# A change to a kernel

A Trainium2 kernel in Tile. Each change is traced through the code before it is run; then its result is given, and at the end why.

## The inputs

From the reference program:

~~~python
D_MODEL = 1024
BATCH = 1
SEQ = 1024
DEPTH = 1
CHUNK = 64
N_MIXERS = 2
SB_HEADS = 16
SB_HEAD_DIM = D_MODEL // SB_HEADS
Q_BLOCK = 128
LRU_WIDTH = D_MODEL
LRU_BLOCKS = 16
LRU_BLOCK_W = LRU_WIDTH // LRU_BLOCKS
LRU_C = 8.0
CONV_W = 4
D_FF = 2816
NORM_EPS = 1e-6
kernel_name = "macaron_stickbreak_rglru_hybrid"
_drawn_inputs = setup_inputs
def setup_inputs(seed: int = 0) -> dict:
    key = jax.random.key(seed)
    keys = iter(jax.random.split(key, 40))
    def normal(shape, scale):
        return jax.random.normal(next(keys), shape, jnp.float32) * scale
    def gain(n):
        return 1.0 + normal((n,), 0.02)
    def lam_init(n):
        a_c = jax.random.uniform(next(keys), (n,), jnp.float32, 0.9, 0.999)
        a = a_c ** (1.0 / LRU_C)
        return jnp.log(a) - jnp.log1p(-a)
    d, f, w = D_MODEL, D_FF, LRU_WIDTH
    p = {}
    p["x"] = normal((BATCH, SEQ, d), 1.0)
    p["l0_ff1_norm"] = gain(d)
    p["l0_ff1_w_in"] = normal((d, 2 * f), d ** -0.5)
    p["l0_ff1_w_out"] = normal((f, d), f ** -0.5)
    p["l0_mix_norm"] = gain(d)
    p["l0_sb_w_qkv"] = normal((d, 3 * SB_HEADS * SB_HEAD_DIM), d ** -0.5)
    p["l0_sb_q_norm"] = gain(SB_HEAD_DIM)
    p["l0_sb_k_norm"] = gain(SB_HEAD_DIM)
    p["l0_sb_w_o"] = normal((SB_HEADS * SB_HEAD_DIM, d), d ** -0.5)
    p["l0_ff2_norm"] = gain(d)
    p["l0_ff2_w_in"] = normal((d, 2 * f), d ** -0.5)
    p["l0_ff2_w_out"] = normal((f, d), f ** -0.5)
    p["l1_ff1_norm"] = gain(d)
    p["l1_ff1_w_in"] = normal((d, 2 * f), d ** -0.5)
    p["l1_ff1_w_out"] = normal((f, d), f ** -0.5)
    p["l1_mix_norm"] = gain(d)
    p["l1_lru_w_in"] = normal((d, 2 * w), d ** -0.5)
    p["l1_lru_conv_w"] = normal((CONV_W, w), CONV_W ** -0.5)
    p["l1_lru_conv_b"] = normal((w,), 0.01)
    p["l1_lru_w_r"] = normal((LRU_BLOCKS, LRU_BLOCK_W, LRU_BLOCK_W), LRU_BLOCK_W ** -0.5)
    p["l1_lru_b_r"] = normal((w,), 0.01)
    p["l1_lru_w_i"] = normal((LRU_BLOCKS, LRU_BLOCK_W, LRU_BLOCK_W), LRU_BLOCK_W ** -0.5)
    p["l1_lru_b_i"] = normal((w,), 0.01)
    p["l1_lru_lambda"] = lam_init(w)
    p["l1_lru_w_o"] = normal((w, d), w ** -0.5)
    p["l1_ff2_norm"] = gain(d)
    p["l1_ff2_w_in"] = normal((d, 2 * f), d ** -0.5)
    p["l1_ff2_w_out"] = normal((f, d), f ** -0.5)
    return p
def setup_inputs(seed=0):
    import zlib
    import numpy as np
    out = dict(_drawn_inputs(seed))
    spreads = {}
    factors = {'l0_ff1_norm': 5.878,
     'l0_mix_norm': 4.449,
     'l0_sb_q_norm': 8.0,
     'l0_sb_k_norm': 8.0,
     'l0_ff2_norm': 8.0}
    for name, (base, spread) in spreads.items():
        noise = np.random.default_rng([zlib.crc32(name.encode()), seed]).standard_normal(out[name].shape)
        drawn = base * np.exp(spread * noise) if base else spread * noise
        out[name] = __import__('jax').numpy.asarray(drawn.astype(out[name].dtype))
    for name, factor in factors.items():
        out[name] = (out[name] * factor).astype(out[name].dtype)
    return out
~~~

## The kernel

This version passes the check below. Parts that the changes do not touch are left out, as marked.

~~~python
from contextlib import ExitStack, contextmanager, nullcontext
from functools import partial
import concourse.bass as bass
import concourse.tile as tile
from concourse import mybir
from concourse._compat import with_exitstack
from concourse.masks import make_identity
F32 = mybir.dt.float32
F32R = mybir.dt.float32r
I32 = mybir.dt.int32
AF = mybir.ActivationFunctionType
ALU = mybir.AluOpType
AX = mybir.AxisListType
PSUM = bass.MemoryType.PSUM
P = 128
T = 1024
D = 1024
F = 2816
H = 16
DH = 64
NT = T // P
KD = D // P
NJ = F // P
NP = H // 2
EPS = 1e-6
NHALF = 512
ORDER = (4, 5, 6, 7, 0, 1, 2, 3)
BANKS = {"bz": 3, "bq": 2, "bt": 2, "bo": 1, "ka": 2, "kc": 2, "kb": 4, "ma": 4, "mb": 4}
ON_POOL = {"wo0", "wo1", "wo2"}
PARTS = {"a": 10.0, "b": 14.0, "c": 21.0, "d": 16.0}
PAIR = sum(PARTS.values())
UNITS = {"a": (1, 1), "b": (0, 0), "c": (1, 0), "d": (0, 1)}
BEFORE = {"a": (0, 1), "b": (1, 1), "c": (0, 0), "d": (1, 0)}
FILLS = {"a": 4, "b": 6, "c": 8, "d": 6}
LOADS = (("c", 14.0), ("c", 15.0), ("d", 9.0), ("d", 10.0))
SHARES = (
# ... lines 37 to 40 left out
TURN, APPLY = 4.0, 2.3
RAW = 6
RH = 4
H_TILES = 8
U_TILES = 18
PLACES = (9, 10, 11, 12, 8, 13, 14, 15, 4, 5, 6, 7, 3, 0, 2, 1)
IN_TURN = ("ka", "kc", "kb", "ma", "mb")
CHUNK = 256
NQ = NJ // 2
CHUNKS = ((0, 1), (2, 3), (4, 5), (6, 7), (8, 9), (10,))
SEVEN = (
    (5, "ma", True, (((0, 0), -1), ((0, 1), 1))),
    (1, "mb", True, (((0, 0), 1), ((1, 1), 1))),
    (4, "ma", True, (((1, 0), 1),)),
    (3, "mb", True, (((0, 1), 1), ((1, 1), 1))),
    (7, "ma", False, (((0, 0), 1),)),
    (2, "mb", True, (((1, 0), 1), ((1, 1), -1))),
    (6, "ma", True, (((1, 1), 1),)),
)
EARLY_CHUNKS = 3
BY_BLOCK = 3
SOON = 40
ON_POOL_H = {2: (1,), 6: (1, 3, 5)}
LATE = ((2, (0, 1)), (4, (2, 3)))
W_OF = {
    1: ((0, 0), (1, 1), "add"), 2: ((0, 0),), 3: ((0, 1), (1, 1), "subtract"), 4: ((1, 0), (0, 0), "subtract"),
    5: ((1, 1),), 6: ((0, 0), (0, 1), "add"), 7: ((1, 0), (1, 1), "add"),
}
H_OF = {
    1: ((0, 0), (1, 1), "add"), 2: ((0, 1), (1, 1), "add"), 3: ((0, 0),), 4: ((1, 1),), 5: ((0, 0), (1, 0), "add"),
    6: ((0, 1), (0, 0), "subtract"), 7: ((1, 0), (1, 1), "subtract"),
}
PROJECTION = ("wa", "wb", "wc", "wd", "x0", "we", "wf", "wg", "wh", "wi", "wj", "wk", "wl", "x1")
WO_FIRST = ("raw2", "raw3", "raw4", "raw5", "wa", "wd", "wb", "wc")
WO_SECOND = ("we", "wf", "wg", "wh", "wi", "wj", "wk", "wl")
EARLY = ("bq",)
ROUND = ("bq", "bt", "bq", "bt", "bo")
@with_exitstack
def macaron_kernel(ctx, tc, x, g1, w1_in, w1_out, gm, w_qkv, gq, gk, w_o, g2, w2_in, w2_out, out):
    nc = tc.nc
    act, dve, pool_e, pe, sp = nc.scalar, nc.vector, nc.gpsimd, nc.tensor, nc.sync
    cpool = ctx.enter_context(tc.tile_pool(name="cpool", bufs=1))
    dram = ctx.enter_context(tc.tile_pool(name="dram", bufs=1, space=bass.MemoryType.DRAM))
    turn = [0]
    place = {"u": 0, "rp": 0, "raw": 0, "rh": 0, "h": 0}
    def lane(name):
        return pool_e if name in ON_POOL else dve
    @contextmanager
    def pools(*names, side=None):
        with ExitStack() as s:
            yield {n: s.enter_context(tc.tile_pool(name=n, bufs=2, side=side, reuse_waits="tile")) for n in names}
    psum = []
    @contextmanager
    def banks(name):
        with tc.tile_pool(name=name, bufs=1, space=PSUM, reuse_waits="tile") as p:
            psum.append((p, {}))
            yield
            psum.pop()
    @contextmanager
    def as_at(mark):
        now = tc.cur_priority
        tc.cur_priority = mark
        yield
        tc.cur_priority = now
    @contextmanager
    def sooner(n):
        n = min(n, tc.cur_priority)
        tc.cur_priority -= n
        yield
        tc.cur_priority += n
    def bank(tag):
        p, used = psum[-1]
        if tag not in IN_TURN:
            return p.tile([P, NHALF], F32, name=tag, bufs=BANKS[tag])
        i = used[tag] = (used.get(tag, -1) + 1) % BANKS[tag]
        return p.tile([P, NHALF], F32, name=f"{tag}{i}", bufs=1)
    def lay_banks():
        p, _ = psum[-1]
        for tag, i in (("ma", 0), ("ma", 1), ("mb", 0), ("mb", 1), ("ma", 2), ("ma", 3), ("mb", 2), ("mb", 3)):
            p.tile([P, NHALF], F32, name=f"{tag}{i}", bufs=1)
    def any_bank(tags=ROUND):
        turn[0] += 1
        return bank(tags[turn[0] % len(tags)])
    below = cpool.tile([P, 16], F32, name="below")
    ident = cpool.tile([P, P], F32, name="ident")
    make_identity(nc, ident)
    xh = cpool.tile([P, KD, T], F32R, name="xh")
    xl = cpool.tile([P, KD, T], F32R, name="xl")
    above = cpool.tile([P, 104], F32, name="above")
    pool_e.memset(below, 0.0)
    pool_e.memset(above, 0.0)
    x_keep = [dram.tile([T, D], F32, name=f"x_keep{i}") for i in range(2)]
    o_keep = [dram.tile([NP * P, T], F32, name=f"o_keep{n}") for n in "hl"]
    def split(raw, hi, lo, engine=None):
        return (
            act.activation(hi, raw, AF.Copy).ins,
            (engine or dve).tensor_tensor(lo, raw, hi.bitcast(F32), op=ALU.subtract).ins,
        )
    def rsqrt(pool, ss, inv_n, y=None):
        shape = list(ss.shape)
        a, u = (pool.tile(shape, F32, name=f"rs_{n}", bufs=2 if y is None else 1) for n in "au")
        if y is None:
            y = pool.tile(shape, F32, name="rs_y")
            dve.tensor_scalar(a, ss, inv_n, EPS, op0=ALU.mult, op1=ALU.add)
        else:
            act.activation(a, ss, AF.Copy, scale=inv_n, bias=EPS)
        dve.tensor_scalar(y.bitcast(I32), a.bitcast(I32), -0.5, -550020641.0, op0=ALU.mult, op1=ALU.add)
        for _ in range(3):
            dve.scalar_tensor_tensor(out=u, in0=y, scalar=0.5, in1=a, op0=ALU.mult, op1=ALU.mult)
            dve.tensor_tensor(u, u, y, op=ALU.mult)
            dve.scalar_tensor_tensor(out=y, in0=u, scalar=1.5, in1=y, op0=ALU.subtract, op1=ALU.mult)
        return y
    def load_gain(pl, g):
        t = pl["xs"].tile([P, D], F32, name="gain", bufs=1)
        sp.dma_start(t, g.broadcast_to([P, D]))
        return t
    HALVES = [slice(c * NHALF, (c + 1) * NHALF) for c in range(2)]
    def rows(tb):
        return slice(tb * P, (tb + 1) * P)
    def squares(pl, row, tbs, ss, halves=(0, 1)):
        for i, tb in enumerate(tbs):
            for h in halves:
                junk = pl["hs"].tile([P, NHALF], F32, name="hs", bufs=1)
                act.activation(junk, row(tb, h), AF.Square, accum_out=ss[:, i, h : h + 1])
    def rates(pl, row, tbs, ss=None):
        n = len(tbs)
        if ss is None:
            ss = pl["xs"].tile([P, n, 2], F32, name="ss")
            squares(pl, row, tbs, ss)
        st = pl["xs"].tile([P, n], F32, name="st")
        dve.tensor_tensor(st, ss[:, :, 0], ss[:, :, 1], op=ALU.add)
        return rsqrt(pl["xs"], st, 1.0 / D)
    def norm(pl, row, tbs, gain, ss=None, r=None, behind=None):
        if r is None:
            r = rates(pl, row, tbs, ss)
        turns = []
        for i, tb in enumerate(tbs):
            xs = pl["xs"].tile([P, D], F32, name="xs")
            with tc.issue_after(behind) if behind is not None else nullcontext():
                for h in range(2):
                    dve.scalar_tensor_tensor(
                        out=xs[:, HALVES[h]], in0=row(tb, h), scalar=r[:, i : i + 1], in1=gain[:, HALVES[h]],
                        op0=ALU.mult, op1=ALU.mult,
                    )
            turns.append(partial(turned, xs, tb))
        return turns
    def turned(xs, tb, bk, tl=None):
        for d in range(2):
            tp = bank(bk)
            for k in range(4):
                pe.transpose(tp[:, k * P : (k + 1) * P], xs[:, (4 * d + k) * P : (4 * d + k + 1) * P], ident)
            dst = (slice(None), slice(4 * d, 4 * d + 4), slice(tb * P, (tb + 1) * P))
            tp = tp.rearrange("p (k c) -> p k c", c=P)
# ... lines 194 to 203 left out
            else:
                dve.tensor_tensor(t3, tp, t3, op=ALU.subtract)
                dve.tensor_tensor(t2, tp, t1, op=ALU.subtract)
                pool_e.tensor_tensor(t4, t4, t2, op=ALU.subtract)
    def mm3(dst, pairs, start=True, stop=True, onto=False):
        n = len(pairs)
        for i, ((ah, al), (bh, bl)) in enumerate(pairs):
            pe.matmul(dst, ah, bh, start=start and i == 0, stop=False, skip_group_check=onto)
            pe.matmul(dst, ah, bl, start=False, stop=False, skip_group_check=onto)
            pe.matmul(dst, al, bh, start=False, stop=stop and i == n - 1, skip_group_check=onto)
    def mixed(pl):
        return [pl[f"tl{i}"].tile([P, 4, NHALF], F32, name=f"tl{i}", bufs=1) for i in range(4)]
    def in_turn(pl, name, n, shape, dt):
        i = place[name] % n
        place[name] += 1
        return pl[f"{name}{i}"].tile(shape, dt, name=name, bufs=1)
    def raw_tile(pl):
        return in_turn(pl, "raw", RAW, [P, D], F32)
    def stream(pl, w_in, q, part):
        c0 = part * F + q * 2 * P
        halves = []
        for d in range(2):
            raw = raw_tile(pl).rearrange("p (k c) -> p k c", k=4)
            sp.dma_start(
                raw, w_in[d * NHALF : (d + 1) * NHALF, c0 : c0 + 2 * P].rearrange("(k p) c -> p k c", p=P)
            )
            halves.append(raw)
        return halves
    def columns(raw, j):
        return raw[:, :, j * P : (j + 1) * P]
    def operand_raw(pl, w_out, keep, m, c):
        qs = CHUNKS[c]
        n = len(qs)
        w_q = w_out.rearrange("(q j p) c -> p q j c", j=2, p=P)
        parts = []
        for j, h in W_OF[m][:2]:
            parts.append(raw_tile(pl).rearrange("p (q c) -> p q c", q=2)[:, :n])
            sp.dma_start(parts[-1], w_q[:, qs[0] : qs[0] + n, j, HALVES[h]])
        h = in_turn(pl, "rh", RH, [P, D], F32) if "rh0" in pl else raw_tile(pl)
        parts.append(h.rearrange("p (q c) -> p q c", q=2)[:, :n])
        sp.dma_start(parts[-1], keep[m][c])
        return parts
    def u_tile(pl):
        return in_turn(pl, "u", U_TILES, [P, 4, P], F32R)
    def small(pl, name):
        if name == "h":
            return in_turn(pl, "h", H_TILES, [P, NHALF], F32)
        return pl[name].tile([P, NHALF], F32, name=name, bufs={"s": 5, "sf": 4, "g": 5}[name])
    def unit(pl, src, engine, behind=None):
        hi, lo = u_tile(pl), u_tile(pl)
        if behind is not None:
            pool_e.tensor_tensor(lo[:, 0, 0:1], behind, behind, op=ALU.mult)
        split(src, hi, lo, engine)
        return hi, lo
    T0, T1 = HALVES[1], HALVES[0]
    def first_weights(pl, raws, behind=None, at=0):
        place["u"], place["h"] = at, at // 2 % H_TILES
        return {
            (j, part): [unit(pl, columns(raws[part][d], j), pool_e, behind) for d in range(2)]
            for part in range(2)
            for j in range(2)
        }
    def first_pair(pl, us, turns):
        hb = {}
        n = 0
        for t, c in ((0, T0), (1, T1)):
# ... lines 270 to 283 left out
            for j in range(2):
                h = small(pl, "h")
                g = pl[f"h{(place['h'] + 3) % H_TILES}"].tile([P, NHALF], F32, name="h", bufs=1)
                act.activation(g, ps[j, 0], AF.Silu)
                dve.tensor_tensor(h, ps[j, 1], g, op=ALU.mult)
                hb[j, t] = h
        return hb
    def ffn_in(pl, w_in, keep, tl, hb, right, last):
        def put(q, hb, behind=None):
            c = next(i for i, qs in enumerate(CHUNKS) if q in qs)
            for m in (3, 4, 1, 2, 6, 5, 7):
                of = H_OF[m]
                src = hb[of[0]]
                if len(of) == 3:
                    src = small(pl, "h")
                    if behind is not None:
                        dve.tensor_scalar(src[:, 0:1], behind, 1.0, None, op0=ALU.mult)
                    dve.tensor_tensor(src, hb[of[0]], hb[of[1]], op=getattr(ALU, of[2]))
                sp.dma_start(keep[m][c][:, q - CHUNKS[c][0], :], src)
        parts = []
        for i in (0, 1, 3):
            hi, lo = (pl[f"t{i}{n}"].tile([P, 4, NHALF], F32R, name=f"t{i}{n}", bufs=1) for n in "hl")
# ... lines 306 to 310 left out
        def quarter(d, c):
            return [(xh[:, 4 * d + k, c], xl[:, 4 * d + k, c]) for k in range(4)]
        b11, b21, b22 = quarter(0, T0), quarter(1, T0), quarter(1, T1)
        t1, t2, t4 = parts
        t3 = quarter(0, T1)
        def prepare(raw, behind=None):
            a11, a12, a21, a22 = (columns(raw[d], j) for j in range(2) for d in range(2))
            f = {}
            us = {}
            def mix(n, x, y, op):
                f[n] = small(pl, "sf").rearrange("p (k c) -> p k c", c=P)
                if behind is not None:
                    dve.tensor_scalar(f[n][:, 0, 0:1], behind, 1.0, None, op0=ALU.mult)
                dve.tensor_tensor(f[n], x, y, op=op)
# ... lines 325 to 328 left out
            us["a12"] = unit(pl, a12, pool_e)
            us["s2"] = unit(pl, f["s2"], pool_e)
            mix("s4", a12, f["s2"], ALU.subtract)
            us["s4"] = unit(pl, f["s4"], pool_e)
            mix("s3", a11, a21, ALU.subtract)
            us["s3"] = unit(pl, f["s3"], pool_e)
            us["a22"] = unit(pl, a22, pool_e)
            return us
        def product(b, w, xs, fresh):
            mm3(b, [((w[0][:, k], w[1][:, k]), xs[k]) for k in range(4)], start=fresh, onto=not fresh)
        def seven(us, result):
            def copy(b):
                s = small(pl, "s")
                act.activation(s, b, AF.Copy)
                return s
            def out(j, t, b, s):
                dve.tensor_tensor(result(j, t), b, s, op=ALU.add)
            a, c = bank("ka"), bank("kc")
            product(a, us["a11"], b11, True)
            s1 = copy(a)
            product(c, us["s1"], t1, True)
            s5 = copy(c)
            b = bank("kb")
            product(b, us["a12"], b21, True)
            out(0, 0, b, s1)
            product(a, us["s2"], t2, False)
            s2 = copy(a)
            product(c, us["s4"], b22, False)
            out(0, 1, c, s2)
            product(a, us["s3"], t3, False)
            s3 = copy(a)
            out(1, 1, a, s5)
            b = bank("kb")
            product(b, us["a22"], t4, True)
            out(1, 0, b, s3)
        more = ExitStack()
        pl = pl | more.enter_context(pools("sf", "s", "g", side="right"))
        before = hb
        for q in range(1, NQ):
            gs, hb = {}, {}
            def gate(j, t):
                gs[j, t] = small(pl, "g")
                return gs[j, t]
            def up(j, t):
                hb[j, t] = small(pl, "h")
                return hb[j, t]
# ... lines 375 to 382 left out
            if q == NQ - 1:
                last()
            seven(us, up)
            for k, h in hb.items():
                pool_e.tensor_tensor(h, h, gs[k], op=ALU.mult)
            put(q, hb)
        more.close()
    def ffn_out(pl, w_out, keep, x_from, ahead, at):
        place["rp"] = 0
        x_sb = [pl[f"x{h}"].tile([P, NT, NHALF], F32, name=f"x{h}", bufs=1) for h in range(2)]
        def room(n):
            i = PLACES[place["rp"] % len(PLACES)]
            place["rp"] += 1
            return pl[f"rp{i}"].tile([P, 2, NHALF], F32R, name="rp", bufs=1)[:, :n]
        def operands(m, c):
            n = len(CHUNKS[c])
            *w, h = ahead.pop((m, c), None) or operand_raw(pl, w_out, keep, m, c)
            if len(w) == 2:
                dve.tensor_tensor(w[0], w[0], w[1], op=getattr(ALU, W_OF[m][2]))
            wh, wl, hh, hl = (room(n) for _ in range(4))
            marks = *split(w[0], wh, wl, pool_e), *split(h, hh, hl, pool_e if c in ON_POOL_H.get(m, ()) else dve)
            return (wh, wl), (hh, hl), marks
        def load(th, h):
            for tb in range(4 * (1 - th), 4 * (1 - th) + 4):
                sp.dma_start(x_sb[h][:, tb, :], x_from[rows(tb), HALVES[h]])
        def finish_late(m, result, ops, part):
            c, ts = LATE[part]
            for t in ts:
                with tc.issue_after(ops[c][2][3]):
                    result(t)
            with tc.issue_after(ops[-1][2][0]), tc.issue_after(ops[-1][2][2]):
                at(x_sb, m, f"end {part}", ops)
        open_banks = {}
        loaded = set()
        for m, tag, fresh, goes in SEVEN:
            last = m == SEVEN[-1][0]
            late = m == SEVEN[-2][0]
            if fresh:
                open_banks[tag] = [bank(tag) for _ in range(4)]
            bs = open_banks[tag]
            ops = [operands(m, c) for c in range(len(CHUNKS))]
            for (th, h), _ in goes:
                if (th, h) not in loaded:
                    load(th, h)
                    loaded.add((th, h))
            def add(ts, cs):
                for c in cs:
                    (wh, wl), (hh, hl), _ = ops[c]
                    for i, q in enumerate(CHUNKS[c]):
                        for t in ts:
                            s = slice(t * P, (t + 1) * P)
                            mm3(
                                bs[t], [((hh[:, i, s], hl[:, i, s]), (wh[:, i], wl[:, i]))],
                                fresh and q == 0, q == NQ - 1, not fresh,
                            )
            def result(t, bs=bs, goes=goes):
                for (th, h), sign in goes:
                    xc = x_sb[h][:, 4 * (1 - th) + t, :]
                    dve.scalar_tensor_tensor(out=xc, in0=bs[t], scalar=0.5 * sign, in1=xc, op0=ALU.mult, op1=ALU.add)
            if last:
                late_result(ops, 0)
            n = len(CHUNKS) - BY_BLOCK if last else len(CHUNKS)
            for c in range(n):
                add(range(4), [c])
                at(x_sb, m, c, ops)
                if last and c == 0:
                    late_result(ops, 1)
            for t in range(4):
                add([t], range(n, len(CHUNKS)))
                if not late:
                    result(t)
                if last:
                    at(x_sb, m, f"block {t}", ops)
            if late:
                late_result = partial(finish_late, m, result)
            else:
                at(x_sb, m, "end", ops)
    def keeps(name):
        return {
            m: [dram.tile([P, len(qs), NHALF], F32, name=f"{name}_{m}_{c}") for c, qs in enumerate(CHUNKS)]
            for m in range(1, 8)
        }
    STREAM = (
# ... lines 466 to 468 left out
    SECOND = (*(f"rh{i}" for i in range(RH)), *(f"rp{i}" for i in range(len(PLACES))), "x0", "x1")
    RAWS = [f"raw{i}" for i in range(RAW)]
    MIXED = [f"tl{i}" for i in (0, 1, 3, 2)]
    SPLIT = [f"t{i}{n}" for i in (0, 1, 3) for n in "hl"]
    def early(pl, w_out, keep, ahead):
        for c in range(EARLY_CHUNKS):
            m = SEVEN[0][0]
            ahead[m, c] = operand_raw(pl, w_out, keep, m, c)
    keep = keeps("k1")
    pending = []
    with pools(*RAWS) as pr:
        ops = {}
        right = ExitStack()
        tl = mixed(right.enter_context(pools(*MIXED, side="right")))
        with banks("ps1"), pools(*STREAM) as pa:
            with pools("x") as px, pools("xs", "hs", side="right") as pl:
                rows_of = {}
                def load_x(tbs):
                    for tb in tbs:
                        rows_of[tb] = px["x"].tile([P, D], F32, name="x", bufs=NT)
                        sp.dma_start(rows_of[tb], x[rows(tb), :])
                def normed(tbs):
                    pending.extend(norm(pl, lambda tb, h: rows_of[tb][:, HALVES[h]], tbs, gain))
                def turn_rows(tbs):
                    while pending:
                        pending.pop(0)("kb", tl)
                    if tbs:
                        normed(tbs)
                load_x(ORDER[:2])
                gain = load_gain(pl, g1)
                ahead = [stream(pr, w1_in, 0, 0)]
                load_x(ORDER[2:4])
                ahead.append(stream(pr, w1_in, 0, 1))
                load_x(ORDER[4:])
                for tb in ORDER[:2]:
                    normed((tb,))
                us = first_weights(pa | pr, ahead, pending[1].args[0][:, D - 1 :])
                turn_rows(ORDER[2:4])
                at = {(0, 3): 4, (1, 1): 6, (2, 1): 8}
                hb = first_pair(
                    pa | pr, us, {w: lambda i=i: turn_rows(ORDER[i : i + 2]) for w, i in at.items()}
                )
            with pools(*SPLIT) as pt:
                ffn_in(pa | pr | pt, w1_in, keep, tl, hb, right, lambda: early(pr, w1_out, keep, ops))
        late, stores = [], []
        norms = ExitStack()
        pn = norms.enter_context(pools("xs", "hs", side="right"))
        with banks("ps2"), pools(*SECOND) as pl:
            lay_banks()
            gain_m = load_gain(pn, gm)
            half = pn["xs"].tile([P, 4, 2], F32, name="half", bufs=1)
            def at(x_sb, m, where, ops):
                def row(tb, h):
                    return x_sb[h][:, tb, :]
                def store(tbs, hs):
                    for tb in tbs:
                        for h in hs:
                            sp.dma_start(x_keep[0][rows(tb), HALVES[h]], row(tb, h))
                def turn_rows(bk, n):
                    for _ in range(n):
                        pending.pop(0)(bk)
                if (m, where) == (7, "end"):
                    pending.extend(norm(pn, row, (4, 5), gain_m))
                    store((4, 5, 6, 7), (0, 1))
                elif (m, where) == (2, 2):
                    turn_rows("ma", 2)
                elif (m, where) == (2, 3):
                    late.append(rates(pn, row, (6, 7)))
                elif (m, where) == (6, 0):
                    pending.extend(norm(pn, row, (6, 7), gain_m, r=late.pop(), behind=ops[4][2][3]))
                elif m == 2 and str(where).startswith("end"):
                    ts = slice(*((0, 2), (2, 4))[int(where[-1])])
                    squares(pn, row, range(4)[ts], half[:, ts], (0,))
                elif m == 6 and str(where).startswith("block"):
                    t = int(where[-1])
                    turn_rows("mb", (2, 0, 0, 1)[t])
                    squares(pn, row, (t,), half[:, t : t + 1], (1,))
                    last_norm = lambda: pending.extend(norm(pn, row, (t,), gain_m, half[:, t : t + 1]))
                    if t < 3:
                        last_norm()
                    else:
                        late.append(last_norm)
                    stores.append(partial(store, (t,), (0, 1)))
            ffn_out(pl | pr, w1_out, keep, x, ops, at)
    on_banks = ExitStack()
    on_banks.enter_context(banks("psa"))
    seen = cpool.tile([P, 2], F32, name="seen")
    marks = []
    with ExitStack() as stack:
        pl = dict(stack.enter_context(pools(
            "raw_qkv", "wq1", "wq0", "wq2", "wq3", "vst0", "qk1", "qk0", "vst1", "sq", "st1", "st0",
        )))
        g_sb = []
        for nm, src in (("gq", gq), ("gk", gk)):
            t = cpool.tile([P, 1], F32, name=nm + "_sb")
            sp.dma_start(t, src)
            g_sb.append(t)
        def weights_of(p, state, behind, after=None):
            wh, wl = state["wq"] = {}, {}
            def step(n, k):
                if k % 4 == 0:
                    wq = pl[f"wq{(2 * p + k // 4) % 4}"]
                    state["h"], state["l"] = (wq.tile([P, 4, 3 * P], F32R, name=f"wq{n}", bufs=1) for n in "hl")
                h_, l_ = state["h"], state["l"]
                raw = pl["raw_qkv"].tile([P, 2, 3, P], F32, name="raw_qkv")
                src = w_qkv[k * P : (k + 2) * P, :].rearrange("(k p) (a c) -> p k a c", p=P, a=3)
                for i in range(2):
                    state["loaded"] = sp.dma_start(raw[:, i], src[:, i, :, p * P : (p + 1) * P]).ins
                ks = slice(k % 4, k % 4 + 2)
                raw = raw.rearrange("p k a c -> p k (a c)")
                for engine, to, f in behind[n]:
                    there = f().to_broadcast([P, 2])
                    engine.tensor_tensor((h_, l_)[to][:, ks, 0], there, there, op=ALU.mult)
                with tc.issue_after(after[k]) if after and k in after else nullcontext():
                    act.activation(h_[:, ks], raw, AF.Copy)
                for i in range(2):
                    k_ = k % 4 + i
                    pool_e.tensor_tensor(l_[:, k_, :], raw[:, i, :], h_[:, k_, :].bitcast(F32), op=ALU.subtract)
                    wh[k + i], wl[k + i] = h_[:, k % 4 + i, :], l_[:, k % 4 + i, :]
            return [partial(step, i // 2, k) for i, k in enumerate((4, 6, 0, 2) if p == 0 else (0, 2, 4, 6))]
        def qkv(p, state):
            def start(half):
                if half:
                    state["v"] = pl[f"vst{p % 2}"].tile([P, NT, 4, DH], F32R, name="vst", bufs=1)
                state["qk", half] = pl[f"qk{half}"].tile([P, 4, 6, DH], F32, name=f"qk{half}", bufs=1)
                state["ssq"] = pl["sq"].tile([P, 4, 4], F32, name="ssq", bufs=1)
            def step(half, i, ks):
                if i == 0 and ks.start == 0:
                    start(half)
                if ks.start == 0:
                    state["ps"] = bank("bq")
                room, ps = state["ps"][:, 3 * P :], state["ps"][:, : 3 * P]
                wh, wl = state["wq"]
                t = rows(half * 4 + i)
                mm3(ps, [((xh[:, k, t], xl[:, k, t]), (wh[k], wl[k])) for k in ks], ks.start == 0, ks.stop == KD)
                if ks.stop == KD:
                    finish(half, i, ps, room)
            def finish(half, i, ps, room):
                qk, ssq, vst = state["qk", half], state["ssq"], state["v"]
                sq = pl["sq"].tile([P, 4, DH], F32, name="sq")
                act.activation(sq.rearrange("p a b -> p (a b)"), ps[:, : 2 * P], AF.Square)
                act.activation(qk[:, i, 0:4].rearrange("p a b -> p (a b)"), ps[:, : 2 * P], AF.Copy)
                pv = ps[:, 2 * P :].rearrange("p (a b) -> p a b", b=DH)
                vh = vst[:, half * 4 + i, 0:4:3, :]
                state["evacuated"] = act.activation(vh, pv, AF.Copy).ins
                dve.tensor_tensor(vst[:, half * 4 + i, 1:3, :], pv, vh.bitcast(F32), op=ALU.subtract)
                dve.tensor_reduce(out=ssq[:, i, :], in_=sq, axis=AX.X, op=ALU.add)
                if i < 3:
                    return
                y = rsqrt(pl["sq"], ssq.rearrange("p a b -> p (a b)"), 1.0 / DH, room[:, :16])
                y = y.rearrange("p (a b) -> p a b", b=4)
                r = state["r"] = pl["sq"].tile([P, 4, 4], F32, name="r", bufs=1)
                dve.tensor_scalar(r[:, :, 0:2], y[:, :, 2:4], 1.0, None, op0=ALU.mult)
                rk = r[:, :, 0:1].unsqueeze(3).to_broadcast([P, 4, 2, DH])
                kv = qk[:, :, 2:3, :].to_broadcast([P, 4, 2, DH])
                pool_e.tensor_tensor(qk[:, :, 4:6, :], kv, rk, op=ALU.mult)
                for to in (2, 3):
                    rk = r[:, :, 1:2].to_broadcast([P, 4, DH])
                    pool_e.tensor_tensor(qk[:, :, to, :], qk[:, :, 3, :], rk, op=ALU.mult)
                f = state["f", half] = pl["sq"].tile([P, 2, 4, 2], F32, name=f"f{half}")
                for n, c in enumerate((0.125, -0.125)):
                    dve.tensor_scalar(f[:, n], y[:, :, 0:2], c, None, op0=ALU.mult)
            return [
                partial(step, half, i, ks)
                for half in (1, 0)
                for i in range(4)
                for ks in (range(0, 3), range(3, 6), range(6, KD))
            ]
        def turned_qk(qk, a0):
            tp = bank("bz")
            for i in range(4):
                src = qk[:, i, a0 : a0 + 2, :].rearrange("p a b -> p (a b)")
                pe.transpose(tp[:, i * P : (i + 1) * P], src, ident)
            return tp
        def parts(tp, g, hi, lo):
            act.activation(hi, tp, AF.Copy, scale=g)
            dve.scalar_tensor_tensor(out=lo, in0=tp, scalar=g, in1=hi.bitcast(F32), op0=ALU.mult, op1=ALU.subtract)
        def prep_q(state, half):
            tp = turned_qk(state["qk", half], 0)
            for i in range(2):
                own, other = slice(i * DH, (i + 1) * DH), slice((1 - i) * DH, (2 - i) * DH)
                q_s = state["q", i, half] = pl[f"st{half}"].tile([P, NHALF], F32R, name=f"q_s{half}")
                parts(tp[own], g_sb[0][own], q_s[own], q_s[other])
        def prep_k(state, hd, half):
            kh_s, kl_s = state["k", hd, half] = [
                pl[f"st{half}"].tile([P, NHALF], F32R, name=f"k{n}_s{half}") for n in "hl"
            ]
            parts(turned_qk(state["qk", half], 4 - 2 * hd), g_sb[1], kh_s, kl_s)
        def scores(state, hd, half):
            w = state["w", hd, half] = {}
            def step(tb, kb):
                L = T - tb * P
                if kb == half:
                    t = pl["w"].tile([P, T - tb % 4 * P], F32, name=f"w{hd}{tb % 4}", bufs=1)
                    om = t[:, L : 2 * L] if half else pl["om"].tile([P, T], F32, name="om")
# ... lines 664 to 675 left out
                for to, sign in ((wt[:, c0 : c0 + n], 0), (z, 1)):
                    act.activation(to, z, AF.Sigmoid, scale=state["f", half][:, sign, tb % 4, hd : hd + 1])
                least = first[:, P : P + 1].to_broadcast([P, n]) if c0 else first[:, :n]
                dve.tensor_tensor_scan(
                    om[:, c0 : c0 + n], z, least, initial=om[:, c0 - 1 : c0] if c0 else 0.0,
                    op0=ALU.mult, op1=ALU.max,
                )
                if c0 == 0:
                    pool_e.memset(wt[:, 0:1], 0.0)
                c1 = max(c0, 1)
                pool_e.tensor_tensor(wt[:, c1 : c0 + n], wt[:, c1 : c0 + n], om[:, c1 - 1 : c0 + n - 1], op=ALU.mult)
            return [partial(step, tb, kb) for tb in range(half * 4, half * 4 + 4) for kb in range(half, 2)]
        def values(state, p, hd, half):
            own, other = slice(hd * DH, (hd + 1) * DH), slice((1 - hd) * DH, (2 - hd) * DH)
            tb0 = half * 4
            now = {}
            def blocks(sb):
                return min(4, sb - tb0 + 1)
            def turn(sbs):
                w = state["w", hd, half]
                tp = bank("bt")
                n = 0
                for sb in sbs:
                    for i in range(max(blocks(sb), 2)):
                        c = (sb - tb0 - i) * P
                        src = w[tb0 + i][:, c : c + P] if i < blocks(sb) else first[:, P : 2 * P]
                        pe.transpose(tp[:, n : n + P], src, ident)
                        n += P
                th, tl = now[sbs] = [pl["th"].tile([P, NHALF], F32R, name=n) for n in ("th", "tl")]
                split(tp[:, :n], th[:, :n], tl[:, :n])
            def apply(sbs):
                if hd == 0 and sbs[0] == NT - 1:
                    state["o", half] = pl["o"].tile([P, NHALF], F32, name=f"o{half}", bufs=1)
# ... lines 709 to 713 left out
                for sb in sbs:
                    n = max(blocks(sb), 2) * P
                    vv = state["v"][:, sb, 2 * hd : 2 * hd + 2, :].rearrange("p a b -> p (a b)")
                    for i, t in enumerate(ts):
                        start, stop = sb == NT - 1 and i == 0, sb == tb0 and i == 1
                        pe.matmul(ot[:, :n], vv, t[:, c : c + n], start=start, stop=stop)
                    c += n
# ... lines 721 to 723 left out
                act.activation(o[own, :], ot[other, :], AF.Copy)
                dve.tensor_tensor(o[own, :], ot[own, :], o[own, :], op=ALU.add)
                if hd == 1 and p < NP - 1:
                    oh, ol = (
                        pl["w"].tile([P, T - i * P], F32R, name=f"w1{i}", bufs=1)[:, :NHALF] for i in (2, 3)
# ... lines 729 to 731 left out
                        sp.dma_start(to[rows(p), HALVES[half]], src.bitcast(F32))
                elif hd == 1:
                    split(o, xh[:, p, HALVES[half]], xl[:, p, HALVES[half]])
            groups = [(sb,) for sb in range(NT - 1, tb0 + 1, -1)] + [(tb0 + 1, tb0)]
            return [(partial(turn, sbs), partial(apply, sbs)) for sbs in groups]
        def load_o(half):
            for i in range(NP - 1):
                for to, src in zip((xh, xl), o_keep):
                    sp.dma_start(to[:, i, HALVES[half]].bitcast(F32), src[rows(i), HALVES[half]])
        states = [{} for _ in range(NP)]
        plan = []
        def spread(steps, t0, t1, at=0.5):
            plan.extend((t0 + (t1 - t0) * (i + at) / len(steps), f) for i, f in enumerate(steps))
        steps = qkv(0, states[0])
        last_x = ((pool_e, 0, lambda: xl[:, KD - 1, T - P : T - P + 1].bitcast(F32)),)
        for f in weights_of(0, states[0], ((), last_x)):
            f()
        with tc.issue_after(states[0]["loaded"]):
            for f in stores:
                f()
        first_q = ((pool_e, 0, lambda: states[0]["qk", 1][:, 0, 0, 0:1]),)
        evacuated = {}
        loads = weights_of(1, states[1], (first_q, first_q), evacuated)
        for i, f in enumerate(steps[:12]):
            f()
            if i == 8:
                evacuated[6] = states[0]["evacuated"]
            if i == 2:
                pending.pop(0)("bt")
                late.pop()()
            elif i in (5, 7, 9, 11):
                loads.pop(0)()
        while pending:
            pending.pop(0)("bt")
        norms.close()
        pl.update(stack.enter_context(pools("om", "w", "first", "th", "o")))
        first = pl["first"].tile([P, NHALF], F32, name="first", bufs=1)
        pool_e.memset(first, 0.0)
        dve.tensor_copy(first[:, :P], ident)
        spread(steps[12:], -30.0, -11.0)
        for p in range(-1, NP):
            this = states[p] if p >= 0 else None
            nxt = states[p + 1] if p < NP - 1 else None
            start, t = {}, PAIR * p
            for part, span in PARTS.items():
                start[part], t = t, t + span
            def put(part, t, f):
                plan.append((start[part] + t, f))
            for part, span in PARTS.items():
                state = nxt if part == "d" else this
# ... lines 782 to 789 left out
            if nxt is not None:
                if p >= 0:
                    fills = qkv(p + 1, nxt)
                    for part, span in PARTS.items():
                        for i in range(FILLS[part]):
                            put(part, (span - (3.0 if part == "d" else 0.0)) * (i + 0.5) / FILLS[part], fills.pop(0))
                put("c", 15.0, partial(prep_q, nxt, 1))
                put("c", 17.5 if p >= 0 else 20.0, partial(prep_k, nxt, 0, 1))
                put("d", 8.0, partial(prep_k, nxt, 1, 1))
            if this is not None:
                put("a", 5.0, partial(prep_q, this, 0))
                put("a", 7.5, partial(prep_k, this, 0, 0))
                put("b", 8.0, partial(prep_k, this, 1, 0))
            if 0 <= p < NP - 2:
                held = (
                    ((dve, 0, lambda s=nxt: s["r"][:, 0, 0:1]), (pool_e, 1, lambda s=nxt: s["qk", 1][:, 0, 4, 0:1])),
                    ((pool_e, 0, lambda s=nxt: s["qk", 0][:, 2, 0, 0:1]),),
                )
                for at, f in zip(LOADS, weights_of(p + 2, states[p + 2], held)):
                    put(*at, f)
            if p == NP - 2:
                def note(i, f):
                    pool_e.tensor_tensor(seen[:, i : i + 1], f(), f(), op=ALU.mult)
                put("c", 14.0, partial(note, 0, lambda s=nxt: s["qk", 1][:, 0, 4, 0:1]))
                put("d", 1.0, partial(note, 1, lambda s=nxt: s["k", 0, 1][1][:, 0:1].bitcast(F32)))
                put("c", 10.0, partial(load_o, 1))
                put("d", 15.5, lambda: marks.append(tc.cur_priority))
            if p == NP - 1:
                put("a", 2.5, partial(load_o, 0))
                for at, _, _ in SHARES:
                    put(*at, lambda: marks.append(tc.cur_priority))
        for _, f in sorted(plan, key=lambda e: e[0]):
            f()
    right = ExitStack()
    tl = mixed(right.enter_context(pools(*MIXED, side="right")))
    keep = keeps("k2")
    after = ExitStack()
    pr = after.enter_context(pools(*RAWS))
    pn = norms.enter_context(pools("xs", "hs", side="right"))
    with pools(*PROJECTION) as pl:
        pl = pl | pr | pn
        x_sb = [pl[f"x{h}"].tile([P, NT, NHALF], F32, name=f"x{h}", bufs=1) for h in range(2)]
        def out_weights(c, k, rooms):
            raw = pl[f"raw{k // 2 % 2}"].tile([P, D], F32, name="raw", bufs=1)
            sp.dma_start(
                raw.rearrange("p (k c) -> p k c", k=2),
                w_o[k * P : (k + 2) * P, c].rearrange("(k p) c -> p k c", p=P),
            )
            h_, l_ = (pl[n].tile([P, D], F32R, name=n.rstrip("2345"), bufs=1) for n in rooms[k : k + 2])
            if c is HALVES[0] and k < 6:
                there = seen[:, k // 2 : k // 2 + 1] if k < 4 else wo[-1][1][:, 0:1].bitcast(F32)
                pool_e.tensor_tensor((l_ if k < 4 else h_)[:, 0:1], there, there, op=ALU.mult)
            split(raw, h_, l_, lane(f"wo{k // 2}") if c is HALVES[0] else dve)
            return [(h_[:, s], l_[:, s]) for s in HALVES]
        def project(tb, ks, h, tags):
            o = any_bank(tags)
            t = rows(tb)
            mm3(o, [((xh[:, k, t], xl[:, k, t]), wo[k]) for k in ks])
            dve.tensor_tensor(x_sb[h][:, tb, :], o, x_sb[h][:, tb, :], op=ALU.add)
        wo = []
        place["raw"] = 2
# ... lines 851 to 861 left out
        gain = load_gain(pl, g2)
# ... lines 863 to 877 left out
    def turn_rest():
        while pending:
            pending.pop(0)("kb", tl)
        norms.close()
    ops = {}
# ... lines 883 to 886 left out
    with banks("ps4"), pools(*SECOND) as pl:
        lay_banks()
        def at(x_sb, m, where, ops):
            tbs, hs = (), ()
            if (m, where) == (7, "end"):
                tbs, hs = (4, 5, 6, 7), (0, 1)
            elif (m, where) == (2, "end 0"):
                tbs, hs = (0, 1), (0,)
            elif (m, where) == (2, "end 1"):
                tbs, hs = (2, 3), (0,)
            elif m == 6 and str(where).startswith("block"):
                tbs, hs = (int(where[-1]),), (1,)
            for tb in tbs:
                for h in hs:
                    sp.dma_start(out[rows(tb), HALVES[h]], x_sb[h][:, tb, :])
        ffn_out(pl | pr, w2_out, keep, x_keep[1], ops, at)
    after.close()
def kernel(**inputs):
    import numpy as np
    import concourse.bacc as bacc
    from concourse.bass_utils import run_bass_kernel_spmd
    def row(g):
        return np.asarray(g).reshape(1, D)
    def twice(g):
        return np.ascontiguousarray(np.concatenate([g, g]).reshape(P, 1))
# ... lines 912 to 927 left out
    aps = {
        k: nc.dram_tensor(k, v.shape, mybir.dt.from_np(v.dtype), kind="ExternalInput").ap()
        for k, v in arrays.items()
    }
    aps["out"] = nc.dram_tensor("out", (T, D), F32, kind="ExternalOutput").ap()
# ... lines 933 to 937 left out
~~~

## The check

Each version is built for the chip and then run in the instruction-level simulator with its race detector on. The run must end, and the outputs must be finite and agree with the reference within bounds. A version can fail by a data race, a semaphore race, a deadlock, NaN or inf, wrong values, a read of memory that it has not written, or a refusal by the build. The simulator fills memory that was never written with NaN and refuses most reads of bytes that still belong to an earlier tile. Tile gives a tile its slot at its first write; tiles of one tag take their slots in the order in which the code first writes them, while other ready work may be reordered; a deadlock over slots is found when the kernel is built.

## Change 1, to the kernel above

~~~diff
--- before.py
+++ after.py
@@ -61,7 +61,7 @@
 BY_BLOCK = 3
 SOON = 40
 ON_POOL_H = {2: (1,), 6: (1, 3, 5)}
-LATE = ((2, (0, 1)), (4, (2, 3)))
+LATE = ((4, (0, 1)), (4, (2, 3)))
 W_OF = {
     1: ((0, 0), (1, 1), "add"), 2: ((0, 0),), 3: ((0, 1), (1, 1), "subtract"), 4: ((1, 0), (0, 0), "subtract"),
     5: ((1, 1),), 6: ((0, 0), (0, 1), "add"), 7: ((1, 0), (1, 1), "add"),
@@ -126,9 +126,11 @@
     make_identity(nc, ident)
     xh = cpool.tile([P, KD, T], F32R, name="xh")
     xl = cpool.tile([P, KD, T], F32R, name="xl")
-    above = cpool.tile([P, 104], F32, name="above")
+    above = cpool.tile([P, 96], F32, name="above")
+    power = cpool.tile([P, 1], F32, name="power")
     pool_e.memset(below, 0.0)
     pool_e.memset(above, 0.0)
+    pool_e.memset(power, -0.5)
     x_keep = [dram.tile([T, D], F32, name=f"x_keep{i}") for i in range(2)]
     o_keep = [dram.tile([NP * P, T], F32, name=f"o_keep{n}") for n in "hl"]
     def split(raw, hi, lo, engine=None):
@@ -150,6 +152,12 @@
             dve.tensor_tensor(u, u, y, op=ALU.mult)
             dve.scalar_tensor_tensor(out=y, in0=u, scalar=1.5, in1=y, op0=ALU.subtract, op1=ALU.mult)
         return y
+    def root(pool, ss, inv_n):
+        n = ss.shape[-1]
+        a, y = (pool.tile([P, n], F32, name=f"rs_{i}", bufs=b) for i, b in (("a", 4), ("y", 2)))
+        pool_e.tensor_scalar(a, ss, inv_n, EPS, op0=ALU.mult, op1=ALU.add)
+        pool_e.tensor_tensor(y, a, power.to_broadcast([P, n]), op=ALU.pow)
+        return y
     def load_gain(pl, g):
         t = pl["xs"].tile([P, D], F32, name="gain", bufs=1)
         sp.dma_start(t, g.broadcast_to([P, D]))
@@ -162,17 +170,17 @@
             for h in halves:
                 junk = pl["hs"].tile([P, NHALF], F32, name="hs", bufs=1)
                 act.activation(junk, row(tb, h), AF.Square, accum_out=ss[:, i, h : h + 1])
-    def rates(pl, row, tbs, ss=None):
+    def rates(pl, row, tbs, ss=None, pooled=False):
         n = len(tbs)
         if ss is None:
             ss = pl["xs"].tile([P, n, 2], F32, name="ss")
             squares(pl, row, tbs, ss)
         st = pl["xs"].tile([P, n], F32, name="st")
-        dve.tensor_tensor(st, ss[:, :, 0], ss[:, :, 1], op=ALU.add)
-        return rsqrt(pl["xs"], st, 1.0 / D)
-    def norm(pl, row, tbs, gain, ss=None, r=None, behind=None):
+        (pool_e if pooled else dve).tensor_tensor(st, ss[:, :, 0], ss[:, :, 1], op=ALU.add)
+        return root(pl["xs"], st, 1.0 / D) if pooled else rsqrt(pl["xs"], st, 1.0 / D)
+    def norm(pl, row, tbs, gain, ss=None, r=None, behind=None, pooled=False):
         if r is None:
-            r = rates(pl, row, tbs, ss)
+            r = rates(pl, row, tbs, ss, pooled)
         turns = []
         for i, tb in enumerate(tbs):
             xs = pl["xs"].tile([P, D], F32, name="xs")
@@ -439,14 +447,12 @@
                 for (th, h), sign in goes:
                     xc = x_sb[h][:, 4 * (1 - th) + t, :]
                     dve.scalar_tensor_tensor(out=xc, in0=bs[t], scalar=0.5 * sign, in1=xc, op0=ALU.mult, op1=ALU.add)
-            if last:
-                late_result(ops, 0)
             n = len(CHUNKS) - BY_BLOCK if last else len(CHUNKS)
             for c in range(n):
                 add(range(4), [c])
                 at(x_sb, m, c, ops)
-                if last and c == 0:
-                    late_result(ops, 1)
+                if last and c < 2:
+                    late_result(ops, c)
             for t in range(4):
                 add([t], range(n, len(CHUNKS)))
                 if not late:
@@ -520,7 +526,7 @@
             def at(x_sb, m, where, ops):
                 def row(tb, h):
                     return x_sb[h][:, tb, :]
-                def store(tbs, hs):
+                def store(row, tbs, hs):
                     for tb in tbs:
                         for h in hs:
                             sp.dma_start(x_keep[0][rows(tb), HALVES[h]], row(tb, h))
@@ -528,12 +534,12 @@
                     for _ in range(n):
                         pending.pop(0)(bk)
                 if (m, where) == (7, "end"):
-                    pending.extend(norm(pn, row, (4, 5), gain_m))
-                    store((4, 5, 6, 7), (0, 1))
+                    pending.extend(norm(pn, row, (4, 5), gain_m, pooled=True))
+                    store(row, (4, 5, 6, 7), (0, 1))
                 elif (m, where) == (2, 2):
                     turn_rows("ma", 2)
                 elif (m, where) == (2, 3):
-                    late.append(rates(pn, row, (6, 7)))
+                    late.append(rates(pn, row, (6, 7), pooled=True))
                 elif (m, where) == (6, 0):
                     pending.extend(norm(pn, row, (6, 7), gain_m, r=late.pop(), behind=ops[4][2][3]))
                 elif m == 2 and str(where).startswith("end"):
@@ -543,12 +549,12 @@
                     t = int(where[-1])
                     turn_rows("mb", (2, 0, 0, 1)[t])
                     squares(pn, row, (t,), half[:, t : t + 1], (1,))
-                    last_norm = lambda: pending.extend(norm(pn, row, (t,), gain_m, half[:, t : t + 1]))
+                    last_norm = lambda: pending.extend(norm(pn, row, (t,), gain_m, half[:, t : t + 1], pooled=True))
                     if t < 3:
                         last_norm()
                     else:
                         late.append(last_norm)
-                    stores.append(partial(store, (t,), (0, 1)))
+                    stores.append(partial(store, row, (t,), (0, 1)))
             ffn_out(pl | pr, w1_out, keep, x, ops, at)
     on_banks = ExitStack()
     on_banks.enter_context(banks("psa"))
@@ -744,7 +750,8 @@
             plan.extend((t0 + (t1 - t0) * (i + at) / len(steps), f) for i, f in enumerate(steps))
         steps = qkv(0, states[0])
         last_x = ((pool_e, 0, lambda: xl[:, KD - 1, T - P : T - P + 1].bitcast(F32)),)
-        for f in weights_of(0, states[0], ((), last_x)):
+        added = ((pool_e, 1, lambda: stores[0].args[0](0, 0)[:, 0:1]),)
+        for f in weights_of(0, states[0], (added, last_x)):
             f()
         with tc.issue_after(states[0]["loaded"]):
             for f in stores:
~~~

### Trace

1. Hunks in order.
 - `LATE`: entry 0 changes from chunk 2 to chunk 4. It affects DVE order only.
 - `above` shrinks from 104 to 96 floats. A new `power` [P,1] is memset to -0.5 on GpSimd.
 - New `root`: tags `rs_a` (4 slots) and `rs_y` (2), with two GpSimd instructions.
 - `rates`/`norm` gain `pooled`.
 - `ffn_out`: `late_result` part 0 moves after chunk 0, part 1 after chunk 1.
 - `store` takes `row`. Three norms become pooled, and the `stores` partial carries `row`.
 - `added`: a new GpSimd write into `l_` of the first qkv weights, reading x_sb[0].

2. Space. `above` was 416 bytes per partition. It is now 384, plus 4 for `power`, which padded to 32 gives 416 again. In the "xs" pool, `rsqrt` held `rs_a` 2, `rs_u` 2 and `rs_y` 2, six small slots; `root` holds 4+2, also six. Does one pool instance see `rs_a` with both 2 and 4 buffers? In the first `pn`, the callers are (7,"end") pooled, (2,3) pooled, (6,0) with `r=late.pop()` given, and `last_norm` pooled. None goes to `rsqrt` there. The `px`-phase "xs" pool and the one reopened after `norms.close()` are other instances; the lines that use the latter are partly left out, but `pooled` defaults to False. Printed lines never read `above`; its uses, if any, are in left-out lines.

3. `root` operands. st is [P,n] with n=2 for (4,5) and (6,7) and n=1 for a block. `pool_e.tensor_tensor(st, ss[:, :, 0], ss[:, :, 1])` reads SBUF tiles written by ACT's `accum_out`. `a`, `y`, `power` are SBUF too, so the Trainium skill's ban on GpSimd touching PSUM is met. `power` is written by `pool_e.memset(power, -0.5)` before any use and broadcast to [P,n]. Value: a = ss/1024 + 1e-6 is positive, so a^-0.5 is finite and equals the old `rsqrt` result within fp32 rounding. Is `pow` accepted in a GpSimd tensor_tensor? The Trainium skill does not say; this stays an open risk.

4. Ordering between the three GpSimd instructions st, a, y. The skill warns that consecutive Pool instructions do not order the eight cores. Each here works partition for partition, so core k reads only what core k wrote; Tile also records the read-after-write and generates the waits. The consumer `dve.scalar_tensor_tensor(... scalar=r[:, i : i + 1])` is a cross-engine dependency on `y` tracked the same way.

5. Slot lives of `rs_y` (2). Allocation 0 is (4,5) at m=7 end, 1 is (6,7) at (2,3), 2 block 0, 3 block 1, 4 block 2, 5 block 3. Allocation 3 needs number 1 freed: its norm readers are traced at (6,0), before block 1. Allocation 5 needs number 3, read by block 1's norm. Block 2's norm in turn needs an xs slot, held by block 0's xs until `turn_rows("mb", ...)` with count 1 at block 3; that transpose needs only block 0's xs and mb banks. `rs_a` has 4 slots, so allocation 4 waits on allocation 0's single reader. No cycle appears.

6. `LATE`. SEVEN ends with m=2 (tag mb, late) and m=6 (tag ma, last). `finish_late` does `with tc.issue_after(ops[c][2][3])`. Marks are act, pool, act, then the lo of h. For m=6, `ON_POOL_H[6]` is (1,3,5), so chunk 4's mark is on DVE and the edge lands on the DVE results. Does this make t=0,1 wait on something that waits on them? Chunk 4 takes four rooms out of sixteen `PLACES`, the ones used four chunks earlier: chunk 0 of m=6. They free after `add(range(4), [0])`, matmuls into ma. ma's earlier users are m=7's results and the (2,2) transposes `turn_rows("ma", 2)`; m=2's results read mb. `rh` with RH=4 likewise returns to chunk 0's h, read by its splits. Part 1 already hung on chunk 4 and is unaffected. No circular edge.

7. Moved calls. Now c=0: add, `at(6,0)`, `late_result(ops, 0)`; c=1: add, at, `late_result(ops, 1)`; c=2: only add and at, since n = 6-3 = 3. Both parts occur exactly once and before block 0. Part 0 runs results t=0,1, then "end 0" squares half[:,0:2] column 0; part 1 covers t=2,3. The squares are held by `issue_after(ops[-1][2][0])` and `[2][2]`, ACT marks of chunk 5. Chunk 5's rooms are chunk 1's, freed by `add(range(4), [1])`. The PE reaches that without mb being read: mb's next writer is block 0's `turn_rows("mb", 2)`, later. So chunk 5 proceeds, squares follow, and `half` is complete for block t: column 1 by `squares(..., (1,))`. In the second layer "end 0"/"end 1" issue the stores to `out` of rows 0-1 and 2-3, half 0, after results. Complete.

8. At (6,0), `norm` of (6,7) takes two xs slots, freed by the (4,5) turns at (2,2). Its DVE writes are also behind chunk 4's mark. It reads rows 6,7, finished by m=7, so being ahead of the late results changes no value.

9. `store(row, tbs, hs)`: the direct call passes `row, (4,5,6,7), (0,1)`; the partial passes `row, (t,), (0,1)`. Each matches the signature. `stores[0].args[0]` is block 0's `row`, so `(0, 0)` gives x_sb[0][:, 0, :] and `[:, 0:1]` is [P,1] F32.

10. `added`. For p=0 the k order is 4, 6, 0, 2, so n=0 is k=4 and 6 in `wq1`. `there` broadcasts to [P,2] and goes to `l_[:, ks, 0]`, two elements, the same form as `last_x`. Then `pool_e.tensor_tensor(l_[:, k_, :], ...)` overwrites those bytes, so the dummy product never reaches a matmul.

11. Could this first write of `l_` need bytes belonging to x0, which it reads? If so x0's release would wait on the instruction that waits for it. From the end of cpool: formerly six raws (24 KiB), four rh (16), sixteen rp (64), so x0 starts near 104 KiB. Now raw_qkv takes 2×3 KiB and wq1 two 6 KiB tiles, about 6-18 KiB: over raw1-raw4. Disjoint from x0, provided pools stack in the order written. Later tiles that reach x0 (around st0 and beyond) are written later, and x0 must live for `stores` and block 3's `last_norm` anyhow, which are traced later than `added`. Reading x0 after its pool is closed therefore adds no new kind of lifetime.

12. Does GpSimd waiting there block x0's producer? The read needs m=2's result on block 0, traced earlier; its requirements (chunk 4 DVE split, m=6 chunk 0 matmuls) use GpSimd splits also traced earlier. The fourth raw_qkv load waits on k=6's subtract, and `stores` waits on that load: a chain, not a loop.

13. Weighing. No certain fault appears. The riskiest new access is the GpSimd read of x_sb[0] into wq1, closed by the layout in step 11 and the overwriting subtract. Remaining doubts are `pow` on GpSimd at the build, and a slot deadlock from the reordered late results. The forecast is a pass.

Verdict before the run: it passes the check (chance of passing: 80 in 100).

### Result

The version passed the check. It also gave the right result on a Trainium2 chip.

## Why change 1 passed

A near version read memory that it had not written, or went out of bounds:

~~~text
RuntimeError: Attempt to read data for sbuf tensor rs_y_274 (id: 32) accessed memory that's uninitialized
~~~

From that version to this one (the hunks that bear on the fault; 7 others are left out):

~~~diff
--- before.py
+++ after.py
@@ -127,7 +127,9 @@
     xh = cpool.tile([P, KD, T], F32R, name="xh")
     xl = cpool.tile([P, KD, T], F32R, name="xl")
-    above = cpool.tile([P, 104], F32, name="above")
+    above = cpool.tile([P, 96], F32, name="above")
+    power = cpool.tile([P, 1], F32, name="power")
     pool_e.memset(below, 0.0)
     pool_e.memset(above, 0.0)
+    pool_e.memset(power, -0.5)
     x_keep = [dram.tile([T, D], F32, name=f"x_keep{i}") for i in range(2)]
     o_keep = [dram.tile([NP * P, T], F32, name=f"o_keep{n}") for n in "hl"]
@@ -151,4 +153,10 @@
             dve.scalar_tensor_tensor(out=y, in0=u, scalar=1.5, in1=y, op0=ALU.subtract, op1=ALU.mult)
         return y
+    def root(pool, ss, inv_n):
+        n = ss.shape[-1]
+        a, y = (pool.tile([P, n], F32, name=f"rs_{i}", bufs=b) for i, b in (("a", 4), ("y", 2)))
+        pool_e.tensor_scalar(a, ss, inv_n, EPS, op0=ALU.mult, op1=ALU.add)
+        pool_e.tensor_tensor(y, a, power.to_broadcast([P, n]), op=ALU.pow)
+        return y
     def load_gain(pl, g):
         t = pl["xs"].tile([P, D], F32, name="gain", bufs=1)
@@ -169,12 +177,9 @@
             squares(pl, row, tbs, ss)
         st = pl["xs"].tile([P, n], F32, name="st")
-        dve.tensor_tensor(st, ss[:, :, 0], ss[:, :, 1], op=ALU.add)
-        y = pl["xs"].tile([P, n], F32, name="rs_y")
-        pool_e.tensor_scalar(st, st, 1.0 / D, EPS, op0=ALU.mult, op1=ALU.add)
-        pool_e.tensor_tensor(y, st, y, op=ALU.pow)
-        return y
-    def norm(pl, row, tbs, gain, ss=None, r=None, behind=None):
+        (pool_e if pooled else dve).tensor_tensor(st, ss[:, :, 0], ss[:, :, 1], op=ALU.add)
+        return root(pl["xs"], st, 1.0 / D) if pooled else rsqrt(pl["xs"], st, 1.0 / D)
+    def norm(pl, row, tbs, gain, ss=None, r=None, behind=None, pooled=False):
         if r is None:
-            r = rates(pl, row, tbs, ss)
+            r = rates(pl, row, tbs, ss, pooled)
         turns = []
         for i, tb in enumerate(tbs):
~~~

The change computes an inverse square root as a power on GpSimd, with the exponent as a tensor operand, so that operand must be written first. It is: `power` lives in `cpool`, `pool_e.memset(power, -0.5)` fills all 128 partitions at the start, and `root` reads `power.to_broadcast([P, n])`. `a` is written by `pool_e.tensor_scalar(a, ss, inv_n, EPS, ...)` one instruction earlier, and `y` is only an output.

The near version had no exponent. Its `rates` took `y` fresh as `rs_y` and issued `pool_e.tensor_tensor(y, st, y, op=ALU.pow)`, so the result tile was also the second input, with nothing written to it. The message names tensor `rs_y_274` and uninitialized memory, which is that operand. There the lines served every caller of `rates`. The message names no call; since the first norm's `y` already had no write, the run likely stopped there.

The deciding rule, from the checker's message and the code, is that each input of a GpSimd `tensor_tensor` is written before it is read. Tile orders accesses, but it has no producer to order here.

The other risk, a GpSimd read of x0 into `l_` after its pool closed, is harmless to values: `pool_e.tensor_tensor(l_[:, k_, :], ...)` overwrites those bytes.

The trace in hindsight. The forecast was right. Step 3 decided it: it names `pool_e.memset(power, -0.5)` as written before any use, which is exactly what the near version lacked. The recounts hold: 416 bytes before and after in step 2, six `rs_y` allocations over two slots in step 5, n = 6-3 = 3 in step 7, and 24+16+64 = 104 KiB in step 11. Step 11 rested on an assumed stacking order of pools, and step 2 left uses of `above` to unprinted lines. The result settles two doubts for this program: the build accepts `pow` on GpSimd, and the moved late results cause no slot deadlock.

To carry over. When a computation moves to an instruction that takes its constant as a tensor operand, check that this operand has a write before the first read, and is not the freshly allocated output with nothing written to it.
